# A change to a kernel

A Trainium2 kernel in Tile. Each change is traced through the code before it is run; then its result is given, and at the end why.

## The inputs

From the reference program:

~~~python
D_MODEL = 2048
BATCH = 1
SEQ = 256
DEPTH = 1
GLA_HEADS = 4
GLA_DK = D_MODEL // (2 * GLA_HEADS)
GLA_DV = D_MODEL // GLA_HEADS
GLA_RANK = 16
GLA_TAU = 16.0
GLA_CHUNK = 64
FOX_HEADS = 8
FOX_DH = 128
FOX_BLOCK = 128
D_FF = 5632
CONV_W = 3
PLE_DIM = 256
LN_EPS = 1e-5
RMS_EPS = 1e-6
ALPHA = (2 * DEPTH) ** 0.25
BETA = (8 * DEPTH) ** -0.25
GLA_QK = GLA_HEADS * GLA_DK
GLA_V = GLA_HEADS * GLA_DV
FOX_W = FOX_HEADS * FOX_DH
SPLITS = (GLA_QK, GLA_QK, GLA_V, GLA_V, GLA_RANK,
          FOX_W, FOX_W, FOX_W, FOX_HEADS,
          D_MODEL, D_MODEL)
N_IN = sum(SPLITS)
kernel_name = "hybrid_gla_fox_gated_merge_deepnorm"
_drawn_inputs = setup_inputs
def setup_inputs(seed: int = 0) -> dict:
    key = jax.random.key(seed)
    ks = jax.random.split(key, 24)
    f32 = jnp.float32
    def nrm(k, shape, scale):
        return jax.random.normal(k, shape, f32) * scale
    L = DEPTH
    return {
        "x": nrm(ks[0], (BATCH, SEQ, D_MODEL), 1.0),
        "p": nrm(ks[1], (DEPTH, BATCH, SEQ, PLE_DIM), 1.0),
        "w_in": nrm(ks[2], (L, D_MODEL, N_IN), D_MODEL ** -0.5),
        "w_gla_lr": nrm(ks[3], (L, GLA_RANK, GLA_QK), GLA_RANK ** -0.5),
        "b_gla_lr": nrm(ks[4], (L, GLA_QK), 0.1),
        "gla_norm_g": 1.0 + nrm(ks[5], (L, GLA_DV), 0.02),
        "b_forget": jax.random.uniform(ks[6], (L, FOX_HEADS), f32, 1.0, 5.0),
        "w_branch_gla": nrm(ks[7], (L, GLA_V, D_MODEL), GLA_V ** -0.5),
        "w_branch_fox": nrm(ks[8], (L, FOX_W, D_MODEL), FOX_W ** -0.5),
        "w_out": nrm(ks[9], (L, D_MODEL, D_MODEL), BETA * D_MODEL ** -0.5),
        "ln1_g": 1.0 + nrm(ks[10], (L, D_MODEL), 0.02),
        "ln1_b": nrm(ks[11], (L, D_MODEL), 0.02),
        "w_gate": nrm(ks[12], (L, D_MODEL, D_FF), D_MODEL ** -0.5),
        "w_up": nrm(ks[13], (L, D_MODEL, D_FF), D_MODEL ** -0.5),
        "conv_w": nrm(ks[14], (L, CONV_W, D_FF), CONV_W ** -0.5),
        "conv_b": nrm(ks[15], (L, D_FF), 0.02),
        "w_down": nrm(ks[16], (L, D_FF, D_MODEL), BETA * D_FF ** -0.5),
        "ln2_g": 1.0 + nrm(ks[17], (L, D_MODEL), 0.02),
        "ln2_b": nrm(ks[18], (L, D_MODEL), 0.02),
        "w_ple_gate": nrm(ks[19], (L, D_MODEL, D_MODEL), D_MODEL ** -0.5),
        "w_ple_proj": nrm(ks[20], (L, PLE_DIM, D_MODEL), BETA * PLE_DIM ** -0.5),
    }
def setup_inputs(seed=0):
    import zlib
    import numpy as np
    out = dict(_drawn_inputs(seed))
    spreads = {}
    factors = {'w_gla_lr': 3.426,
     'b_gla_lr': 8.0,
     'gla_norm_g': 8.0,
     'ln1_g': 2.847,
     'ln1_b': 2.868,
     'conv_b': 8.0,
     'ln2_g': 2.95,
     'ln2_b': 2.962}
    for name, (base, spread) in spreads.items():
        noise = np.random.default_rng([zlib.crc32(name.encode()), seed]).standard_normal(out[name].shape)
        drawn = base * np.exp(spread * noise) if base else spread * noise
        out[name] = __import__('jax').numpy.asarray(drawn.astype(out[name].dtype))
    for name, factor in factors.items():
        out[name] = (out[name] * factor).astype(out[name].dtype)
    return out
~~~

## The kernel

This version passes the check below. Parts that the changes do not touch are left out, as marked.

~~~python
from contextlib import ExitStack
import numpy as np
import concourse.bass as bass
import concourse.tile as tile
from concourse import mybir
from concourse._compat import with_exitstack
F32 = mybir.dt.float32
F32R = mybir.dt.float32r
BF16 = mybir.dt.bfloat16
U8 = mybir.dt.uint8
AF = mybir.ActivationFunctionType
ALU = mybir.AluOpType
AX = mybir.AxisListType
PSUM = bass.MemoryType.PSUM
DRAM = bass.MemoryType.DRAM
P = 128
D = 2048
S = 256
DFF = 5632
NF = DFF // P
H = 4
DK = 256
FH = 8
TAU = 16.0
ALPHA = 2 ** 0.25
LN_EPS = 1e-5
RMS_EPS = 1e-6
NEG = -1.0e30
NS = 1048
P_STAT = 5000
P_LN1 = (2000, 2000)
P_LN2 = (4000, 1000)
ZN_DVE = (0,)
AFF_DVE = (0, 2)
LN_ORDER = (1, 0, 3, 2)
GROWS = 96
PAD = 16
LPAD = 24
XSTAT = (*range(32, 64), *range(120, 136), *range(224, 284))
S8W = 2048
DN0 = 224
DNP = (1, 2, 4, 5, 7, 8, 10, 11, 13, 14, 16, 18)
DNW = (DNP, DNP[1:-1])
COMB0 = 6
LATE_LO = (137, 138)
PIN_LO = (270, 271)
WH = 1152
HSTEP = 48
OFF = dict(gq=0, gk=1024, gv=2048, gr=4096, glr=6144, fq=6160, fk=7184, fv=8208,
           ff=9232, ma=9240, mb=11288)
@with_exitstack
def tile_block(ctx: ExitStack, tc: tile.TileContext, wu, xw, wfv, wpp, xT_in, x_in, pT_in, wlr,
               chan, gnorm, lng, ident_in, mask_in, cmask_in, out):
    nc = tc.nc
    cst = ctx.enter_context(tc.tile_pool(name="cst", bufs=1))
    wide = ctx.enter_context(tc.tile_pool(name="wide", bufs=6))
    big = ctx.enter_context(tc.tile_pool(name="big", bufs=15))
    ring = ctx.enter_context(tc.tile_pool(name="ring", bufs=4))
    sm = ctx.enter_context(tc.tile_pool(name="sm", bufs=2))
    early = ctx.enter_context(ExitStack())
    ec = early.enter_context(tc.tile_pool(name="ec", bufs=1))
    pmm = ctx.enter_context(tc.tile_pool(name="pmm", bufs=6, space=PSUM))
    pmx = ctx.enter_context(tc.tile_pool(name="pmx", bufs=2, space=PSUM))
    dr = ctx.enter_context(tc.tile_pool(name="dr", bufs=1, space=DRAM))
    chn = cst.tile([P, chan.shape[1]], F32, name="chn")
    ident = cst.tile([P, P], F32, name="ident")
    mhalf = cst.tile([P, 1], F32, name="mhalf")
    st1 = [cst.tile([P, 4, 6], F32, name=f"st1{t}") for t in range(2)]
    st20 = cst.tile([P, 4, 6], F32, name="st20")
    pad = cst.tile([P, PAD], F32, name="pad")
    def s8(shape, dt=F32, name=None):
        t = big.tile([P, S8W], dt, tag="S8", name=name)
        n = int(np.prod(shape[1:]))
        t = t[:shape[0], :n]
        if len(shape) == 3:
            return t.rearrange("p (a b) -> p a b", b=shape[2])
        if len(shape) == 4:
            return t.rearrange("p (a b c) -> p a b c", b=shape[2], c=shape[3])
        return t
    def w_tile(tag, dt, name, u):
        if tag == "lo":
            return wide.tile([P, 1024], dt, tag=tag, name=name)
        o = 0 if u in XSTAT else HSTEP
        return wide.tile([P, WH], dt, tag=tag, name=name)[:, o:o + 1024]
    def t1(name):
        return sm.tile([P, 256], F32, tag="t1", bufs=6, name=name)
    def t2(name):
        return sm.tile([P, 512], F32, tag="t2", bufs=6, name=name)
    def mmtile(name):
        return pmm.tile([P, 512], F32, tag="mm", name=name)
    def mxtile(name):
        return pmx.tile([P, 512], F32, tag="mx", name=name)
    def copy(o, i, scale=1.0):
        nc.scalar.activation(o, i, AF.Copy, bias=0.0, scale=scale)
    ctx.enter_context(tc.manual_schedule(engines={mybir.EngineType.SP}))
    w0 = wide.tile([P, 1024], F32, tag="lo", name="w0")[:, 0:384]
    nc.scalar.dma_start(w0, xw[256 * P:640 * P].rearrange("(p n) -> p n", n=384))
    tc.keep_in_program_order(nc.scalar.preload_act_table_set("natural_log_exp_and_others"))
    warm = sm.tile([P, 512], BF16, tag="t1", bufs=6, name="warm")
    nc.vector.memset(warm, 0.0)
    pw_ = mmtile("warm_ps")
    for _ in range(8):
# ... lines 103 to 108 left out
    tsd = dr.tile([len(units7), P, 1024], F32, name="tsd")
    def prep_seven(u):
        low = ring.tile([P, 1024], F32, tag="raw", bufs=4, name=f"raw{u}")
        top = s8([P, 1536], name=f"top{u}")
        nc.sync.dma_start(low, wu[u, :, 0:1024])
        nc.sync.dma_start(top[:, 0:1024], tsd[tsi[u]])
        nc.sync.dma_start(top[:, 1024:1536], wu[u, :, 1536:2048])
        his, los, ts = [], [], []
        def split(hi, lo, b):
            copy(hi, b)
            nc.vector.tensor_tensor(lo, b, hi.bitcast(F32), ALU.subtract)
        def sevenths(h, b):
            t = s8([P, 2, 1024], F32R, name=f"ts{u}_{h}")
            split(t[:, 0, :], t[:, 1, :], b)
            ts.insert(0, t)
        for h, b in enumerate((top[:, 1024:1536], low)):
            hi = w_tile("hi", F32R, f"hi{u}_{h}", u)
            lo = w_tile("lo", F32R, f"lo{u}_{h}", u)
            n = b.shape[1]
            his.append(hi)
            los.append(lo)
            if h == 0:
                sums[u](hi[:, 512:1024], lo[:, 512:1024])
            split(hi[:, 0:n], lo[:, 0:n], b)
        pair = low.rearrange("p (a b) -> p a b", b=512)
        nc.vector.tensor_tensor(pair, pair, top[:, 512:1024].unsqueeze(1).broadcast_to([P, 2, 512]),
                                ALU.subtract)
        sevenths(1, top[:, 0:1024])
        sevenths(0, low)
        ready[u] = (his, los, ts)
    def prep():
        u = n_prep[0]
        n_prep[0] += 1
        if u in sums:
            prep_seven(u)
            return
        his, los = [], []
        for h in range(2):
            raw = ring.tile([P, 1024], F32, tag="raw", bufs=4, name=f"raw{u}_{h}")
            nc.sync.dma_start(raw, wu[u, :, h * 1024:(h + 1) * 1024])
            hi = w_tile("hi", F32R, f"hi{u}_{h}", u)
            c = nc.scalar.activation(hi, raw, AF.Copy, bias=0.0, scale=1.0)
            if h == 0 and u > DN0:
                tc.keep_in_program_order(c)
            lo = w_tile("lo", F32R, f"lo{u}_{h}", u)
            def rest(lo=lo, raw=raw, hi=hi):
                return nc.vector.tensor_tensor(lo, raw, hi.bitcast(F32), ALU.subtract)
            if u in LATE_LO:
                later.setdefault(u, []).append(rest)
            elif u in PIN_LO:
                tc.keep_in_program_order(rest())
            else:
                rest()
            his.append(hi)
            los.append(lo)
        ready[u] = (his, los)
    n_used = [0]
    NU = wu.shape[0]
    def unit(ahead=3):
        u = n_used[0]
        n_used[0] += 1
        while n_prep[0] < min(NU, u + ahead):
            prep()
        return ready.pop(u)
    xT = [s8([P, 4, 512], F32R, name=f"xT{g}") for g in range(4)]
    def load_x(g, k0, k1):
        for k in range(k0, k1, 2):
            e = slice(k, k + 2)
            raw = t2("xraw").rearrange("p (k t) -> p k t", t=S)
            nc.sync.dma_start(raw, xT_in[2 * g + k // 2].rearrange("p (k t) -> p k t", t=S))
            copy(xT[g][:, e, 0:256], raw)
            nc.vector.tensor_tensor(xT[g][:, e, 256:512], raw,
                                    xT[g][:, e, 0:256].bitcast(F32), ALU.subtract)
    c_blr, c_bf = 0, 8
    c_g1, c_b1, c_g2, c_b2 = 9, 25, 41, 57
    c_cw = 73
    c_cb = c_cw + 3 * NF
    mask = ec.tile([P, 8, 256], U8, name="mask")
    cmask = ec.tile([P, 256], F32, name="cmask")
    gnb = ec.tile([P, 512], F32, name="gnb")
    reset = ec.tile([P, 256], F32, name="reset")
    ones = ec.tile([P, P], F32R, name="ones")
    gSt = ec.tile([P, 256], F32R, name="gSt")
# ... lines 192 to 195 left out
    def load_consts():
        nc.sync.dma_start(ident, ident_in)
        nc.sync.dma_start(chn, chan)
        nc.sync.dma_start(cmask, cmask_in)
    def load_consts2():
        nc.sync.dma_start(gnb, gnorm.broadcast_to([P, 512]))
        for i in range(2):
            maskf = ring.tile([P, 4, 256], F32, tag="raw", bufs=4, name=f"maskf{i}")
            nc.sync.dma_start(maskf, mask_in[:, 8 * i:8 * i + 8, :].rearrange(
                "p (l t) n -> p l (t n)", t=2))
            nc.gpsimd.tensor_copy(mask[:, 4 * i:4 * i + 4, :], maskf)
    def w_unit(ps, hi, lo, act, kts, first, last, hoff=0):
        n = len(kts)
        for i, kt in enumerate(kts):
            a = act[kt // 4]
            w0 = (hoff + i) * P
            nc.tensor.matmul(ps, lhsT=hi[i // 8 if hoff == 0 else 0][:, w0 % 1024:w0 % 1024 + P],
                             rhs=a[:, kt % 4, :], start=first and i == 0, stop=False)
            nc.tensor.matmul(ps[:, 256:512],
                             lhsT=lo[i // 8 if hoff == 0 else 0][:, w0 % 1024:w0 % 1024 + P],
                             rhs=a[:, kt % 4, 0:256], start=False, stop=last and i == n - 1)
    def w_phase(ps, hi, lo, act, t, kts, part=slice(None)):
        p4 = ps.rearrange("p (s t n) -> p s t n", s=2, t=2)
        for kt in kts[part]:
            a = act[kt // 4][:, kt % 4, :]
            w = slice(kt % 8 * P, kt % 8 * P + P)
            nc.tensor.matmul(p4[:, :, t, :], lhsT=hi[kt // 8][:, w],
                             rhs=a.rearrange("p (s t n) -> p s t n", s=2, t=2)[:, :, t, :],
                             start=t == 0 and kt == kts[0], stop=False)
            if t == 1:
                nc.tensor.matmul(ps[:, 256:512], lhsT=lo[kt // 8][:, w], rhs=a[:, 0:256],
                                 start=False, stop=kt == kts[-1])
    def comb(ps, o, scale=1.0):
        tmp = t1("tmp")
        copy(tmp, ps[:, 256:512], scale)
        a = ps[:, 0:256]
        if len(o.shape) == 3:
            a, tmp = [v.rearrange("p (t n) -> p t n", t=2) for v in (a, tmp)]
        if scale == 1.0:
            nc.vector.tensor_tensor(o, a, tmp, ALU.add)
        else:
            nc.vector.scalar_tensor_tensor(o, a, scale, tmp, ALU.mult, ALU.add)
    def x_mm(banks, w, a, toks, first, last, cs=(0, 1), part=None):
        hi, lo = w
        for t in toks:
            ah = a[:, t * P:t * P + P]
            al = a[:, 256 + t * P:256 + t * P + P]
            for i, (x, v) in enumerate(((ah, hi), (ah, lo), (al, hi))):
                for c in cs:
                    bs = banks[t][c]
                    m = 512 // len(bs)
                    for j in range(len(bs)) if part is None else (part,):
                        o = c * 512 + j * m
                        nc.tensor.matmul(bs[j][:, 0:m], lhsT=x, rhs=v[:, o:o + m],
                                         start=first and i == 0, stop=last and i == 2)
    def seven(banks, ms, w, act, kt, first, last):
        (h0, h1), (l0, l1), ts = w
        a0, a1 = [act[k // 4][:, k % 4, :] for k in (kt, kt + 1)]
# ... lines 254 to 269 left out
    def x_sums(ae, ao, o):
        d = [o[:, i * P:i * P + P] for i in range(4)]
        a11, a21, a12, a22 = ae[:, 0:P], ae[:, P:256], ao[:, 0:P], ao[:, P:256]
        for dst, a, b, op in ((d[0], a21, a22, ALU.add), (d[1], d[0], a11, ALU.subtract),
                              (d[2], a21, a11, ALU.subtract), (d[3], a12, d[1], ALU.subtract)):
            nc.vector.tensor_tensor(dst, a, b, op)
    mixers = []
    def pull(n):
        for _ in range(n):
            while mixers:
                try:
                    next(mixers[0])
                    break
                except StopIteration:
                    mixers.pop(0)
    def x_half(name, act, K, evac, pulls=0, head=0, tail=0, mid=None, done=None, end=None,
               fine=False, ws=(), joined=None):
        ms = []
        banks = [[[mmtile(f"{name}_{t}{c}")] for c in range(2)] for t in range(2)]
        if fine:
            banks[1][1].append(mxtile(f"{name}_11b"))
        n = K // 2
        def mm(i, w, toks, cs=(0, 1), part=None):
            for j in range(2):
                kt = 2 * i + j
                x_mm(banks, (w[0][j], w[1][j]), act[kt // 4][:, kt % 4, :], toks,
                     kt == 0, kt == K - 1, cs, part)
        us = [unit() for _ in range(head)]
        for t in range(2):
            for i, w in enumerate(us):
                mm(i, w, (t,))
        for i in range(head, n - tail):
            if i in ws:
                if i == ws[0]:
                    ms.extend(mmtile(f"{name}m{j}") if j % 2 == 0 else mxtile(f"{name}m{j}")
                              for j in range(4))
                seven(banks, ms, unit(), act, 2 * i, i == ws[0], i == ws[-1])
                if i == ws[-1]:
                    joined(ms)
            else:
                mm(i, unit(), (0, 1))
            pull(pulls)
            if mid is not None and i in mid:
                mid[i]()
        us = [unit() for _ in range(tail)]
        def tail_mm(t, c, i):
            mm(n - tail + i, us[i], (t,), (c,))
            if i == tail - 1:
                evac(t, c, banks[t][c][0])
        if end is not None:
            end(tail_mm)
            return
        for t in range(2):
            for c in range(2):
                bs = banks[t][c]
                for j, ps in enumerate(bs):
                    for i, w in enumerate(us):
                        mm(n - tail + i, w, (t,), (c,), j)
                    if len(bs) == 1:
                        evac(t, c, ps)
                    else:
                        evac(t, c, ps[:, 0:256], (256 * j, 256 * j + 256))
            if done is not None:
                done(t)
    def log_sigmoid(z, o, m, n):
        az = t2("az")
        nc.scalar.activation(az[:m, :n], z, AF.Abs, bias=0.0, scale=1.0)
        nc.scalar.activation(az[:m, :n], az[:m, :n], AF.Exp, bias=0.0, scale=-1.0)
        nc.scalar.activation(az[:m, :n], az[:m, :n], AF.Ln, bias=1.0, scale=1.0)
        nc.vector.scalar_tensor_tensor(o, z, 0.0, az[:m, :n], ALU.min, ALU.subtract)
# ... lines 340 to 342 left out
    def fv_split(hi, lo, raw, e):
        copy(hi[:, e], raw)
        nc.vector.tensor_tensor(lo[:, e], raw, hi[:, e].bitcast(F32), ALU.subtract)
    def fv_places(u, h):
        return s8([P, NS], F32R, name=f"fvhi{u}_{h}"), s8([P, NS], F32R, name=f"fvlo{u}_{h}")
    def fv_prep(u, hs=(0, 1)):
        his, los = [], []
        for h in hs:
            raw = wide.tile([P, WH], F32, tag="hi", name=f"fvraw{u}_{h}")[:, 0:NS]
            hi, lo = fv_places(u, h)
            nc.sync.dma_start(raw, wfv[u, h])
            fv_split(hi, lo, raw, slice(0, NS))
            his.append(hi)
            los.append(lo)
        return his, los
# ... lines 358 to 360 left out
    w1 = wide.tile([P, 1024], F32, tag="lo", name="w1")[:, 0:920]
    nc.sync.dma_start(w1, xw[640 * P:].rearrange("(p n) -> p n", n=920))
    def x_split(k, x):
        xk = xT[0][:, k, :]
        copy(xk[:, 0:256], x)
        nc.vector.tensor_tensor(xk[:, 256:512], x, xk[:, 0:256].bitcast(F32), ALU.subtract)
# ... lines 367 to 376 left out
        hi, lo = fvu[u]
# ... lines 378 to 424 left out
    cd = dr.tile([FH, 256], F32, name="cd")
# ... lines 426 to 434 left out
    zl = sm.tile([FH, 1], F32, tag="zl", bufs=1, name="zl")
# ... lines 436 to 441 left out
    ct = sm.tile([P, 2 * FH], F32, tag="ct", bufs=1, name="ct")
    zc_ = ec.tile([FH, 256], F32, name="zc")
    nc.vector.tensor_copy(zc_, zf[:, :256])
    def fox_columns():
        pct = mxtile("pct")
        for t in range(2):
            nc.tensor.transpose(pct[:, 8 * t:8 * t + FH], zc_[:, t * P:t * P + P],
                                ident[:FH, :FH])
        copy(ct, pct[:, 0:2 * FH])
    gq, gk, gb = [s8([P, H, 512], name=n) for n in ("gq", "gk", "gb")]
    gt = sm.tile([P, H, 2, 1], F32, tag="gt", bufs=1, name="gt")
# ... lines 453 to 475 left out
    def gates_gen():
        for h in range(H):
            gla_gates(h)
            yield
        fox_columns()
    mixers.append(gates_gen())
    ofT = [s8([P, 4, 512], F32R, name=f"ofT{i}") for i in range(2)]
    def fox_gen():
        lgs, sts, ptss = {}, {}, {}
        halves = ((256, 128), (0, 256))
        def logits(h):
# ... lines 487 to 496 left out
            st = sts[h] = sm.tile([P, 8], F32, tag="fst", name="fst")
            nc.vector.tensor_reduce(st[:, 0:1], lg[:, 256:384], AX.X, ALU.max, negate=True)
            nc.vector.tensor_reduce(st[:, 1:2], lg[:, 0:256], AX.X, ALU.max, negate=True)
        def softmax(h):
            lg, st = lgs[h], sts.pop(h)
            for t, (o, n) in enumerate(halves):
                nc.scalar.activation(lg[:, o:o + n], lg[:, o:o + n], AF.Exp,
                                     bias=st[:, t:t + 1], scale=1.0,
                                     accum_out=st[:, 2 + t:3 + t])
            nc.vector.reciprocal(st[:, 4:6], st[:, 2:4])
            for t, (o, n) in enumerate(halves):
                nc.vector.tensor_scalar(lg[:, o:o + n], lg[:, o:o + n], st[:, 4 + t:5 + t],
                                        None, ALU.mult)
        def turn(h):
            lg = lgs.pop(h)
            pt = mxtile(f"pt{h}")
            for i, d in enumerate((1, 2, 0)):
                nc.tensor.transpose(pt[:, d * P:d * P + P], lg[:, i * P:i * P + P], ident)
            pts = ptss[h] = t2("pts")[:, 0:384]
            copy(pts, pt[:, 0:384])
        def values(h):
            pts = ptss.pop(h)
            po = mxtile(f"po{h}")
            nc.tensor.matmul(po[:, 0:256], lhsT=fv[:, 0, h * P:h * P + P], rhs=pts[:, 0:256],
                             start=True, stop=False)
            nc.tensor.matmul(po[:, 128:256], lhsT=fv[:, 1, h * P:h * P + P],
                             rhs=pts[:, 256:384], start=False, stop=True)
            dst = ofT[h // 4][:, h % 4, :]
            copy(dst[:, 0:256], po[:, 0:256])
            nc.vector.tensor_tensor(dst[:, 256:512], po[:, 0:256],
                                    dst[:, 0:256].bitcast(F32), ALU.subtract)
# ... lines 528 to 542 left out
    for nm, dst, sc in (("fq", fq, P ** -0.5), ("fk", fk, 1.0)):
# ... lines 544 to 554 left out
    for nm, dst, sc in (("q", gq, 1.0 / 16.0), ("k", gk, 1.0)):
# ... lines 556 to 568 left out
    def a_gen():
        it = 0
        for h in range(H):
            q, k, b = gq[:, h, :], gk[:, h, :], gb[:, h, :]
            A = at[h] = at_all[:, h, :]
# ... lines 574 to 579 left out
            phl = sm.tile([P, 2, 2, P], F32R, tag="t2", bufs=6, name="phl")
# ... lines 581 to 589 left out
            for lev in range(1, 9):
                L = 1 << lev
# ... lines 592 to 636 left out
    for nh in range(2):
        def ev_v(t, c, ps, nh=nh):
            copy(vg[2 * nh + c][:, 0, t, :], ps)
        x_half(f"gv{nh}", xT, 16, ev_v, pulls=2)
    for nh in range(2):
        def ev_r(t, c, ps, nh=nh):
            th = t2("th")
            nc.scalar.activation(th, ps, AF.Tanh, bias=0.0, scale=0.5)
            nc.vector.scalar_tensor_tensor(th, th, 1.0, ps, ALU.add, ALU.mult)
            nc.vector.scalar_tensor_tensor(vg[2 * nh + c][:, 1, t, :], th, 0.5, gnb,
                                           ALU.mult, ALU.mult)
        x_half(f"gr{nh}", xT, 16, ev_r, pulls=2)
    oT = [None] * H
    def o_gen():
        parts, ogs = {}, {}
        def split(h):
            vs = s8([P, 2, 2, 512], F32R, name=f"vs{h}")
            copy(vs[:, 0], vg[h][:, 0])
            nc.vector.tensor_tensor(vs[:, 1], vg[h][:, 0], vs[:, 0].bitcast(F32), ALU.subtract)
            ah, al = [sm.tile([P, 384], F32R, tag="t2", bufs=6, name=n) for n in ("ath", "atl")]
            copy(ah, at[h])
            nc.vector.tensor_tensor(al, at[h], ah.bitcast(F32), ALU.subtract)
            parts[h] = vs, ah, al
        def product(h):
            vs, ah, al = parts.pop(h)
            for t in range(2):
# ... lines 663 to 669 left out
                st = sm.tile([P, 2], F32, tag="gst", name="gst")
# ... lines 671 to 676 left out
                nc.vector.scalar_tensor_tensor(og, po, st[:, 1:2], vg[h][:, 1, t, :],
                                               ALU.mult, ALU.mult)
        def turn(h):
            oT[h] = s8([P, 4, 512], F32R, name=f"oT{h}")
            for t in range(2):
                og = ogs.pop((h, t))
                pt = mxtile(f"gt{h}_{t}")
                for i in range(4):
                    nc.tensor.transpose(pt[:, i * P:i * P + P], og[:, i * P:i * P + P], ident)
                split_T(pt, oT[h], t)
        for h in range(H):
# ... lines 688 to 693 left out
            yield
    def split_T(pt, dst, t):
        p3 = pt.rearrange("p (k t) -> p k t", t=P)
        hi = dst[:, :, t * P:t * P + P]
        copy(hi, p3)
        nc.vector.tensor_tensor(dst[:, :, 256 + t * P:256 + t * P + P], p3,
                                hi.bitcast(F32), ALU.subtract)
# ... lines 701 to 703 left out
        hi, lo = unit()
# ... lines 705 to 708 left out
        nc.scalar.activation(dst, dst, AF.Tanh, bias=0.0, scale=0.5)
# ... lines 710 to 713 left out
    late = ctx.enter_context(tc.tile_pool(name="late", bufs=1))
    late.tile([P, LPAD], F32, name="lpad")
    mT = [s8([P, 4, 512], F32R, name=f"mT{i}") for i in range(4)]
    fhl = None
    for n in range(16):
        hi, lo = unit()
# ... lines 720 to 724 left out
        j = n % 2
        w_unit(psb, fhl[0][j:j + 1], fhl[1][j:j + 1], ofT, range(8), True, True)
        ya = t1("ya")
        yb = t1("yb")
# ... lines 729 to 735 left out
        dst = mT[n // 4][:, n % 4, :]
        copy(dst[:, 0:256], ya, 0.5)
        nc.vector.scalar_tensor_tensor(dst[:, 256:512], ya, 0.5, dst[:, 0:256].bitcast(F32),
                                       ALU.mult, ALU.subtract)
    x1d = dr.tile([2, P, 2048], F32, name="x1d")
    ppd = dr.tile([2, P, 1024], F32, name="ppd")
    def ln_out(zs, stats, t, act_out, cg, cb, nm, prio):
        z = zs[t]
        mv = sm.tile([P, 8], F32, tag="mv", name="mv")
        with tc.high_priority(P_STAT):
            nc.vector.bn_aggr(mv[:, 0:2], stats[t])
            nc.vector.tensor_scalar(mv[:, 2:3], mv[:, 1:2], LN_EPS, None, ALU.add)
            nc.gpsimd.tensor_tensor(mv[:, 3:4], mv[:, 2:3], mhalf, ALU.pow)
            nc.vector.tensor_scalar(mv[:, 4:5], mv[:, 0:1], -1.0, mv[:, 3:4], ALU.mult, ALU.mult)
        with tc.high_priority(prio):
            for g in range(4):
                zc = z[:, g * 512:g * 512 + 512]
                if g in ZN_DVE:
                    nc.vector.tensor_scalar(zc, zc, mv[:, 0:1], mv[:, 3:4], ALU.subtract,
                                            ALU.mult)
                else:
                    nc.scalar.activation(zc, zc, AF.Identity, scale=mv[:, 3:4], bias=mv[:, 4:5])
                pt = mxtile(f"pt{nm}{t}{g}")
                for i in range(4):
                    nc.tensor.transpose(pt[:, i * P:i * P + P], zc[:, i * P:i * P + P], ident)
                y = t2("lny").rearrange("p (k t) -> p k t", t=P)
                for i in range(4):
                    kt = 4 * g + i
                    gc, bc = chn[:, cg + kt:cg + kt + 1], chn[:, cb + kt:cb + kt + 1]
                    src = pt[:, i * P:i * P + P]
                    if i % 2:
                        nc.scalar.activation(y[:, i, :], src, AF.Identity, scale=gc, bias=bc)
                    else:
                        nc.vector.tensor_scalar(y[:, i, :], src, gc, bc, ALU.mult, ALU.add)
                hi = act_out[g][:, :, t * P:t * P + P]
                copy(hi, y)
                nc.vector.tensor_tensor(act_out[g][:, :, 256 + t * P:256 + t * P + P], y,
                                        hi.bitcast(F32), ALU.subtract)
    def ln_steps(zs, stats, t, act_out, gb_, cg, cb, nm):
        z = zs[t]
        mv = sm.tile([P, 8], F32, tag="mv", name="mv")
        def stat():
            with tc.high_priority(P_STAT):
                nc.vector.bn_aggr(mv[:, 0:2], stats[t])
                nc.vector.tensor_scalar(mv[:, 2:3], mv[:, 1:2], LN_EPS, None, ALU.add)
                nc.gpsimd.tensor_tensor(mv[:, 3:4], mv[:, 2:3], mhalf, ALU.pow)
                nc.vector.tensor_scalar(mv[:, 4:5], mv[:, 0:1], -1.0, mv[:, 3:4],
                                        ALU.mult, ALU.mult)
        def norm(g, keep=lambda ins: None):
            e = slice(g * 512, g * 512 + 512)
            zc = z[:, e]
            with tc.high_priority(P_LN1[t]):
                if g in AFF_DVE:
                    keep(nc.vector.scalar_tensor_tensor(zc, zc, mv[:, 0:1], gb_[0][:, e],
                                                        ALU.subtract, ALU.mult))
                    nc.vector.scalar_tensor_tensor(zc, zc, mv[:, 3:4], gb_[1][:, e],
                                                   ALU.mult, ALU.add)
                else:
                    keep(nc.scalar.activation(zc, zc, AF.Identity, scale=mv[:, 3:4],
                                              bias=mv[:, 4:5]))
        def turn(g):
            zc = z[:, g * 512:g * 512 + 512]
            with tc.high_priority(P_LN1[t]):
                pt = mxtile(f"pt{nm}{t}{g}")
                for i in range(4):
                    nc.tensor.transpose(pt[:, i * P:i * P + P], zc[:, i * P:i * P + P], ident)
                if g in AFF_DVE:
                    split_T(pt, act_out[g], t)
                    return
                y = t2("lny").rearrange("p (k t) -> p k t", t=P)
                for i in range(4):
                    kt = 4 * g + i
                    gc, bc = chn[:, cg + kt:cg + kt + 1], chn[:, cb + kt:cb + kt + 1]
                    src = pt[:, i * P:i * P + P]
                    if i % 2 == 0:
                        nc.scalar.activation(y[:, i, :], src, AF.Identity, scale=gc, bias=bc)
                    else:
                        nc.vector.tensor_scalar(y[:, i, :], src, gc, bc, ALU.mult, ALU.add)
                hi = act_out[g][:, :, t * P:t * P + P]
                copy(hi, y)
                nc.vector.tensor_tensor(act_out[g][:, :, 256 + t * P:256 + t * P + P], y,
                                        hi.bitcast(F32), ALU.subtract)
        return stat, norm, turn
    def residual(name, act, K, zs, stats, mid, done=None, end=None, ws=((), ())):
        for nh in range(2):
            def zp(t, c, nh=nh):
                g = 2 * nh + c
                return zs[t][:, g * 512:g * 512 + 512]
            def ev(t, c, ps, nh=nh, zp=zp):
                zc = zp(t, c)
                with tc.high_priority(P_STAT):
                    if ws[nh]:
                        nc.vector.tensor_tensor(zc, zc, ps, ALU.add)
                    else:
                        nc.vector.scalar_tensor_tensor(zc, zc, ALPHA, ps, ALU.mult, ALU.add)
                    nc.vector.bn_stats(stats[t][:, 2 * nh + c, :], zc)
            def joined(ms, zp=zp):
                p1, p5, p7, p6 = ms
                u = t2("ju")
                def onto(t, c, p):
                    with tc.high_priority(P_STAT):
                        nc.vector.scalar_tensor_tensor(zp(t, c), zp(t, c), ALPHA, p, ALU.mult,
                                                       ALU.add)
                def plus(o, a, p):
                    with tc.high_priority(P_STAT):
                        nc.vector.tensor_tensor(o, a, p, ALU.add)
                with tc.high_priority(P_STAT):
                    tc.keep_in_program_order(nc.scalar.activation(u, p1, AF.Copy, bias=0.0,
                                                                  scale=1.0))
                    tc.keep_in_program_order(nc.vector.scalar_tensor_tensor(
                        zp(0, 0), zp(0, 0), ALPHA, p1, ALU.mult, ALU.add))
                plus(u, u, p6)
                onto(0, 1, u)
                plus(u, u, p7)
                onto(1, 0, u)
                plus(u, u, p5)
                onto(1, 1, u)
                plus(zp(0, 1), zp(0, 1), p5)
            x_half(f"{name}{nh}", act, K, ev, tail=2 if nh == 1 else 0, mid=mid[nh],
                   done=done if nh == 1 else None, end=end if nh == 1 else None, ws=ws[nh],
                   joined=joined)
    def affine(zs, gb_, after, gs=range(4)):
        for t in range(2):
            for g in gs:
                zc = zs[t][:, g * 512:g * 512 + 512]
                for b, op in zip(gb_, (ALU.mult, ALU.add)):
                    tc.keep_in_program_order(nc.vector.tensor_tensor(
                        zc, zc, b[:, g * 512:g * 512 + 512], op))
                    yield
            after(t)
    def load_gain(li):
        gb_ = [s8([P, 2048], name=f"lnb{li}{i}") for i in range(2)]
        for i in range(2):
            nc.sync.dma_start(gb_[i], lng[2 * li + i].broadcast_to([P, 2048]))
        return gb_
    def ple_prep(half):
        w = [s8([P, 2048], F32R, name=f"pw{half}{i}") for i in range(2)]
        pt_ = s8([P, 2, 512], F32R, name=f"pTs{half}")
        pTs = [pt_[:, k, :] for k in range(2)]
        for k in range(2):
            raw = ring.tile([P, 1024], F32, tag="raw", bufs=4, name=f"praw{half}{k}")
            nc.sync.dma_start(raw, wpp[half, :, k * 1024:k * 1024 + 1024])
            o = slice(k * 1024, k * 1024 + 1024)
            copy(w[0][:, o], raw)
            nc.vector.tensor_tensor(w[1][:, o], raw, w[0][:, o].bitcast(F32), ALU.subtract)
        pT = t2("pTr").rearrange("p (k t) -> p k t", t=S)
        nc.sync.dma_start(pT, pT_in)
        for k in range(2):
            copy(pTs[k][:, 0:256], pT[:, k, :])
            nc.vector.tensor_tensor(pTs[k][:, 256:512], pT[:, k, :],
                                    pTs[k][:, 0:256].bitcast(F32), ALU.subtract)
        return w, pTs
    def ple_proj(half, w, pTs):
        banks = [[[mmtile(f"pp{half}{t}{c}")] for c in range(2)] for t in range(2)]
        for k in range(2):
            o = slice(k * 1024, k * 1024 + 1024)
            x_mm(banks, (w[0][:, o], w[1][:, o]), pTs[k], (0, 1), k == 0, k == 1)
        return banks
    z1 = [s8([P, 2048], name=f"z1{t}") for t in range(2)]
    gain = [None, None]
    def mid1(t):
        nc.sync.dma_start(z1[t], x_in[t])
    def mid1g():
        gain[0] = load_gain(0)
    x1T = [s8([P, 4, 512], F32R, name=f"x1T{g}") for g in range(4)]
    pq, first = [], []
    def end1(tail_mm):
        with tc.manual_schedule(engines={mybir.EngineType.PE}):
            pb = [[[mmtile(f"pp0{t}{c}")] for c in range(2)] for t in range(2)]
            ps, us = [], []
            def proj(k, t):
                o = slice(k * 1024, k * 1024 + 1024)
                w, pTs = pq[0]
                x_mm(pb, (w[0][:, o], w[1][:, o]), pTs[k], (t,), k == 0, k == 1)
            def put(t):
                for c in range(2):
                    o = t2("ppo")
                    tc.keep_in_program_order(nc.scalar.activation(
                        o, pb[t][c][0], AF.Copy, bias=0.0, scale=1.0))
                    nc.gpsimd.dma_start(ppd[t, :, c * 512:c * 512 + 512], o)
            kts = [4 * g + i for g in LN_ORDER for i in range(4)]
            def phase0(i):
                us.append(unit(3 - i))
                ps.append(mmtile(("psg0", "psu0", "psg1")[i]))
                w_phase(ps[i], *us[i], x1T, 0, kts)
            def phase1(j):
                for i in range(3):
                    w_phase(ps[i], *us[i], x1T, 1, kts, slice(4 * j, 4 * j + 4))
# ... lines 924 to 926 left out
            G = LN_ORDER
# ... lines 928 to 946 left out
            u1, u2 = LATE_LO
            def low(u, i):
                with tc.high_priority(P_LN1[1]):
                    keep(later[u][i]())
# ... lines 951 to 979 left out
    hT = [None] * 11
    hsd = dr.tile([len(DNP), P, 2, 512], F32, name="hsd")
    before = [None]
    def h_sums(i):
        j = DNP.index(i)
        def load(h, l):
            nc.gpsimd.dma_start(h.bitcast(F32), hsd[j, :, 0, :])
            nc.gpsimd.dma_start(l.bitcast(F32), hsd[j, :, 1, :])
        return load
    for nh in range(2):
        for i in DNW[nh]:
            sums[DN0 + nh * (NF // 2) + i] = h_sums(i)
    def lt(shape, dt, name):
        return late.tile(shape, dt, name=name)
    def gate_up(name):
        if first:
            return first.pop(0)
        hi, lo = unit()
        ps = mmtile(name)
        w_unit(ps, hi, lo, x1T, range(16), True, True)
        return ps
    def combine(u):
        c = s8([P, 2048], name=f"comb{u}")
        nc.sync.dma_start(c[:, 0:1536], wu[u, :, 512:2048])
        yield
        for o in (512, 1024):
            nc.vector.tensor_tensor(c[:, o:o + 512], c[:, o:o + 512], c[:, o - 512:o], ALU.subtract)
        nc.gpsimd.dma_start(tsd[tsi[u]], c[:, 512:1536])
    combs = []
    for n in range(NF):
# ... lines 1010 to 1029 left out
        nc.scalar.activation(y, y, AF.Gelu_apprx_tanh, bias=0.0, scale=1.0)
# ... lines 1031 to 1037 left out
        if n % 2 == 1 and n // 2 in DNP:
            sf = t2("hs")
            x_sums(before[0], y, sf)
            for i, nm in enumerate(("hsh", "hsl")):
                sp = sm.tile([P, 512], F32R, tag="t2", bufs=6, name=nm)
# ... lines 1043 to 1045 left out
                else:
                    nc.vector.tensor_tensor(sp, sf, sh.bitcast(F32), ALU.subtract)
                nc.gpsimd.dma_start(hsd[DNP.index(n // 2), :, i, :], sp.bitcast(F32))
        before[0] = y
        if n >= 4:
            pull(1)
    z2 = [s8([P, 2048], name=f"z2{t}") for t in range(2)]
    st2 = [st20, sm.tile([P, 4, 6], F32, tag="st2", bufs=1, name="st21")]
    def mid2(t):
        nc.sync.dma_start(z2[t], x1d[t])
    def mid2a():
        gain[1] = load_gain(1)
    def mid2b():
        pq.append(ple_prep(1))
    x2T = [s8([P, 4, 512], F32R, name=f"x2T{g}") for g in range(4)]
    pb, pq = [], []
    def done2(t):
        if t == 1:
            pb.extend(ple_proj(1, *pq[0]))
        ln_out(z2, st2, t, x2T, c_g2, c_b2, "l2", P_LN2[t])
    residual("dn", hT, NF, z2, st2, ({16: lambda: mid2(0), 17: lambda: mid2(1)}, {8: mid2a, NF // 2 - 5: mid2b}), done2, ws=DNW)
    pp = [s8([P, 2, 1024], name=f"ppk{i}") for i in range(2)]
    for t in range(2):
        for c in range(2):
            copy(pp[1][:, t, c * 512:c * 512 + 512], pb[t][c][0])
    mixers.append(affine(z2, gain[1], lambda t: None))
    def mid3():
        for t in range(2):
            nc.sync.dma_start(pp[0][:, t, :], ppd[t])
    for nh in range(2):
        def ev_o(t, c, ps, ab=(0, 512), nh=nh):
            th = t2("tho")
            r = t2("res")
            e = slice(*ab)
            w = slice(c * 512 + ab[0], c * 512 + ab[1])
            o = slice(nh * 1024 + w.start, nh * 1024 + w.stop)
            nc.scalar.activation(th[:, e], ps, AF.Tanh, bias=0.0, scale=0.5)
            nc.vector.scalar_tensor_tensor(th[:, e], th[:, e], 1.0, pp[nh][:, t, w],
                                           ALU.add, ALU.mult)
            nc.vector.scalar_tensor_tensor(r[:, e], th[:, e], 0.5, z2[t][:, o],
                                           ALU.mult, ALU.add)
            nc.sync.dma_start(out[t, :, o], r[:, e])
        x_half(f"pg{nh}", x2T, 16, ev_o, pulls=3, head=2 if nh == 0 else 0,
               tail=2 if nh == 1 else 0, mid={4: mid3} if nh == 0 else None,
               fine=nh == 1)
    assert n_used[0] == NU, (n_used[0], NU)
def _wst(w):
    k, n = w.shape
    kt, nt = k // P, n // P
    per = 2048 // (kt * P)
    a = w.reshape(kt, P, nt // per, per, P).transpose(2, 1, 3, 0, 4)
    return a.reshape(nt // per, P, 2048)
def _xst(w):
    k, n = w.shape
    a = w.reshape(k // 256, 2, P, n // 1024, 1024).transpose(3, 0, 2, 1, 4)
    return a.reshape((k // 256) * (n // 1024), P, 2048)
def _swap(a, ps):
    a = a.reshape(-1, P, 4, 512)
    for n in ps:
        a[n] = a[n][:, [2, 0, 1, 3]]
    return a.reshape(-1, P, 2048)
def _fold(a):
    return np.concatenate([a[:P], a[P:][::-1]], 0)
def _chan(v):
    return v.reshape(-1, P).T
def _layout(i):
# ... lines 1112 to 1139 left out
    for lev in range(1, 8):
        L = 1 << lev
# ... lines 1142 to 1153 left out
def kernel(**inputs):
# ... lines 1155 to 1160 left out
    for name, a in host.items():
        a = np.ascontiguousarray(a)
        arrays[f"in_{name}_dram"] = a
        args.append(nc.dram_tensor(f"in_{name}_dram", a.shape, mybir.dt.from_np(a.dtype),
                                   kind="ExternalInput").ap())
    o = nc.dram_tensor("out_0_dram", (2, P, D), F32, kind="ExternalOutput").ap()
# ... lines 1167 to 1171 left out
~~~

## The check

Each version is built for the chip and then run in the instruction-level simulator with its race detector on. The run must end, and the outputs must be finite and agree with the reference within bounds. A version can fail by a data race, a semaphore race, a deadlock, NaN or inf, wrong values, a read of memory that it has not written, or a refusal by the build. The simulator fills memory that was never written with NaN and refuses most reads of bytes that still belong to an earlier tile. Tile gives a tile its slot at its first write; tiles of one tag take their slots in the order in which the code first writes them, while other ready work may be reordered; a deadlock over slots is found when the kernel is built.

## Change 1, to the kernel above

~~~diff
--- before.py
+++ after.py
@@ -43,6 +43,8 @@
 DNW = (DNP, DNP[1:-1])
 COMB0 = 6
 LATE_LO = (137, 138)
+APART = (269, 270)
+PIN = ()
 PIN_LO = (270, 271)
 WH = 1152
 HSTEP = 48
@@ -136,24 +138,30 @@
         sevenths(1, top[:, 0:1024])
         sevenths(0, low)
         ready[u] = (his, los, ts)
-    def prep():
+    def prep(later_lo=False):
         u = n_prep[0]
         n_prep[0] += 1
         if u in sums:
             prep_seven(u)
             return
-        his, los = [], []
+        his, los, rests = [], [], []
         for h in range(2):
             raw = ring.tile([P, 1024], F32, tag="raw", bufs=4, name=f"raw{u}_{h}")
             nc.sync.dma_start(raw, wu[u, :, h * 1024:(h + 1) * 1024])
-            hi = w_tile("hi", F32R, f"hi{u}_{h}", u)
+            if u in APART:
+                both = s8([P, 2, 1024], F32R, name=f"hl{u}_{h}")
+                hi, lo = both[:, 0, :], both[:, 1, :]
+            else:
+                hi = w_tile("hi", F32R, f"hi{u}_{h}", u)
+                lo = w_tile("lo", F32R, f"lo{u}_{h}", u)
             c = nc.scalar.activation(hi, raw, AF.Copy, bias=0.0, scale=1.0)
             if h == 0 and u > DN0:
                 tc.keep_in_program_order(c)
-            lo = w_tile("lo", F32R, f"lo{u}_{h}", u)
             def rest(lo=lo, raw=raw, hi=hi):
                 return nc.vector.tensor_tensor(lo, raw, hi.bitcast(F32), ALU.subtract)
-            if u in LATE_LO:
+            if later_lo:
+                rests.append(rest)
+            elif u in LATE_LO:
                 later.setdefault(u, []).append(rest)
             elif u in PIN_LO:
                 tc.keep_in_program_order(rest())
@@ -162,6 +170,7 @@
             his.append(hi)
             los.append(lo)
         ready[u] = (his, los)
+        return rests
     n_used = [0]
     NU = wu.shape[0]
     def unit(ahead=3):
@@ -283,7 +292,7 @@
                 except StopIteration:
                     mixers.pop(0)
     def x_half(name, act, K, evac, pulls=0, head=0, tail=0, mid=None, done=None, end=None,
-               fine=False, ws=(), joined=None):
+               fine=False, ws=(), joined=None, begin=None):
         ms = []
         banks = [[[mmtile(f"{name}_{t}{c}")] for c in range(2)] for t in range(2)]
         if fine:
@@ -294,10 +303,9 @@
                 kt = 2 * i + j
                 x_mm(banks, (w[0][j], w[1][j]), act[kt // 4][:, kt % 4, :], toks,
                      kt == 0, kt == K - 1, cs, part)
-        us = [unit() for _ in range(head)]
-        for t in range(2):
-            for i, w in enumerate(us):
-                mm(i, w, (t,))
+        us = [unit(2) for _ in range(head)]
+        if begin is not None:
+            begin(lambda i, t: mm(i, us[i], (t,)))
         for i in range(head, n - tail):
             if i in ws:
                 if i == ws[0]:
@@ -739,38 +747,45 @@
                                        ALU.mult, ALU.subtract)
     x1d = dr.tile([2, P, 2048], F32, name="x1d")
     ppd = dr.tile([2, P, 1024], F32, name="ppd")
-    def ln_out(zs, stats, t, act_out, cg, cb, nm, prio):
+    def ln_parts(zs, stats, t, act_out, cg, cb, nm):
         z = zs[t]
         mv = sm.tile([P, 8], F32, tag="mv", name="mv")
-        with tc.high_priority(P_STAT):
+        pts, ys = {}, {}
+        def stat0():
             nc.vector.bn_aggr(mv[:, 0:2], stats[t])
             nc.vector.tensor_scalar(mv[:, 2:3], mv[:, 1:2], LN_EPS, None, ALU.add)
             nc.gpsimd.tensor_tensor(mv[:, 3:4], mv[:, 2:3], mhalf, ALU.pow)
+        def stat1():
             nc.vector.tensor_scalar(mv[:, 4:5], mv[:, 0:1], -1.0, mv[:, 3:4], ALU.mult, ALU.mult)
-        with tc.high_priority(prio):
-            for g in range(4):
-                zc = z[:, g * 512:g * 512 + 512]
-                if g in ZN_DVE:
-                    nc.vector.tensor_scalar(zc, zc, mv[:, 0:1], mv[:, 3:4], ALU.subtract,
-                                            ALU.mult)
+        def norm(g):
+            zc = z[:, g * 512:g * 512 + 512]
+            if g in ZN_DVE:
+                nc.vector.tensor_scalar(zc, zc, mv[:, 0:1], mv[:, 3:4], ALU.subtract, ALU.mult)
+            else:
+                nc.scalar.activation(zc, zc, AF.Identity, scale=mv[:, 3:4], bias=mv[:, 4:5])
+        def turn(g):
+            pts[g] = mxtile(f"pt{nm}{t}{g}")
+            for i in range(4):
+                o = g * 512 + i * P
+                nc.tensor.transpose(pts[g][:, i * P:i * P + P], z[:, o:o + P], ident)
+        def scale(g, half):
+            if g not in ys:
+                ys[g] = t2("lny").rearrange("p (k t) -> p k t", t=P)
+            for i in range(half, 4, 2):
+                kt = 4 * g + i
+                gc, bc = chn[:, cg + kt:cg + kt + 1], chn[:, cb + kt:cb + kt + 1]
+                src = pts[g][:, i * P:i * P + P]
+                if half:
+                    nc.scalar.activation(ys[g][:, i, :], src, AF.Identity, scale=gc, bias=bc)
                 else:
-                    nc.scalar.activation(zc, zc, AF.Identity, scale=mv[:, 3:4], bias=mv[:, 4:5])
-                pt = mxtile(f"pt{nm}{t}{g}")
-                for i in range(4):
-                    nc.tensor.transpose(pt[:, i * P:i * P + P], zc[:, i * P:i * P + P], ident)
-                y = t2("lny").rearrange("p (k t) -> p k t", t=P)
-                for i in range(4):
-                    kt = 4 * g + i
-                    gc, bc = chn[:, cg + kt:cg + kt + 1], chn[:, cb + kt:cb + kt + 1]
-                    src = pt[:, i * P:i * P + P]
-                    if i % 2:
-                        nc.scalar.activation(y[:, i, :], src, AF.Identity, scale=gc, bias=bc)
-                    else:
-                        nc.vector.tensor_scalar(y[:, i, :], src, gc, bc, ALU.mult, ALU.add)
-                hi = act_out[g][:, :, t * P:t * P + P]
-                copy(hi, y)
-                nc.vector.tensor_tensor(act_out[g][:, :, 256 + t * P:256 + t * P + P], y,
-                                        hi.bitcast(F32), ALU.subtract)
+                    nc.vector.tensor_scalar(ys[g][:, i, :], src, gc, bc, ALU.mult, ALU.add)
+        def high(g):
+            copy(act_out[g][:, :, t * P:t * P + P], ys[g])
+        def low(g):
+            hi = act_out[g][:, :, t * P:t * P + P]
+            nc.vector.tensor_tensor(act_out[g][:, :, 256 + t * P:256 + t * P + P], ys[g],
+                                    hi.bitcast(F32), ALU.subtract)
+        return stat0, stat1, norm, turn, scale, high, low
     def ln_steps(zs, stats, t, act_out, gb_, cg, cb, nm):
         z = zs[t]
         mv = sm.tile([P, 8], F32, tag="mv", name="mv")
@@ -885,12 +900,6 @@
             nc.vector.tensor_tensor(pTs[k][:, 256:512], pT[:, k, :],
                                     pTs[k][:, 0:256].bitcast(F32), ALU.subtract)
         return w, pTs
-    def ple_proj(half, w, pTs):
-        banks = [[[mmtile(f"pp{half}{t}{c}")] for c in range(2)] for t in range(2)]
-        for k in range(2):
-            o = slice(k * 1024, k * 1024 + 1024)
-            x_mm(banks, (w[0][:, o], w[1][:, o]), pTs[k], (0, 1), k == 0, k == 1)
-        return banks
     z1 = [s8([P, 2048], name=f"z1{t}") for t in range(2)]
     gain = [None, None]
     def mid1(t):
@@ -1059,15 +1068,84 @@
         pq.append(ple_prep(1))
     x2T = [s8([P, 4, 512], F32R, name=f"x2T{g}") for g in range(4)]
     pb, pq = [], []
-    def done2(t):
-        if t == 1:
-            pb.extend(ple_proj(1, *pq[0]))
-        ln_out(z2, st2, t, x2T, c_g2, c_b2, "l2", P_LN2[t])
-    residual("dn", hT, NF, z2, st2, ({16: lambda: mid2(0), 17: lambda: mid2(1)}, {8: mid2a, NF // 2 - 5: mid2b}), done2, ws=DNW)
-    pp = [s8([P, 2, 1024], name=f"ppk{i}") for i in range(2)]
-    for t in range(2):
+    border = ExitStack()
+    parts = []
+    def end2(tail_mm):
+        E = mybir.EngineType
+        border.enter_context(tc.manual_schedule(engines={E.PE, E.Activation, E.DVE}))
+        parts.extend(ln_parts(z2, st2, t, x2T, c_g2, c_b2, "l2") for t in range(2))
+        stat0, stat0b, norm0, turn0, scale0, high0, low0 = parts[0]
+        stat1, stat1b, norm1, turn1, scale1, high1, low1 = parts[1]
+        for i in range(2):
+            tail_mm(0, 0, i)
+        rests = prep(True)
+        rests[0]()
+        for i in range(2):
+            tail_mm(0, 1, i)
+        stat0()
+        stat0b()
+        for g in range(4):
+            norm0(g)
+        for i in range(2):
+            tail_mm(1, 0, i)
+        rests[1]()
+        for i in range(2):
+            tail_mm(1, 1, i)
+        w, pTs = pq[0]
+        pb.extend([[mmtile(f"pp1{t}{c}")] for c in range(2)] for t in range(2))
+        def proj(k, t):
+            o = slice(k * 1024, k * 1024 + 1024)
+            x_mm(pb, (w[0][:, o], w[1][:, o]), pTs[k], (t,), k == 0, k == 1)
+        turn0(0)
+        proj(0, 0)
+        scale0(0, 1)
+        high0(0)
+        scale0(0, 0)
+        stat1()
+        low0(0)
+        stat1b()
+        norm1(0)
+        turn0(1)
+        proj(0, 1)
+        scale0(1, 1)
+        high0(1)
+        norm1(1)
+        scale0(1, 0)
+        turn0(2)
+        proj(1, 0)
+        scale0(2, 1)
+        high0(2)
+        norm1(2)
+        scale0(2, 0)
+        low0(1)
+        turn0(3)
+        proj(1, 1)
+        scale0(3, 1)
+        high0(3)
+        norm1(3)
+        scale0(3, 0)
+        low0(2)
+        low0(3)
+    def put(t):
         for c in range(2):
             copy(pp[1][:, t, c * 512:c * 512 + 512], pb[t][c][0])
+    def begin3(mm):
+        stat, statb, norm, turn, scale, high, low = parts[1]
+        for g, (i, t) in enumerate(((0, 0), (1, 0), (0, 1), (1, 1))):
+            if g < 2:
+                put(g)
+            turn(g)
+            scale(g, 1)
+            high(g)
+            scale(g, 0)
+            if g > 0:
+                low(g - 1)
+            if g == 3:
+                low(g)
+            mm(i, t)
+        border.close()
+    residual("dn", hT, NF, z2, st2, ({16: lambda: mid2(0), 17: lambda: mid2(1)}, {8: mid2a, NF // 2 - 5: mid2b}), end=end2, ws=DNW)
+    pp = [s8([P, 2, 1024], name=f"ppk{i}") for i in range(2)]
     mixers.append(affine(z2, gain[1], lambda t: None))
     def mid3():
         for t in range(2):
@@ -1087,7 +1165,7 @@
             nc.sync.dma_start(out[t, :, o], r[:, e])
         x_half(f"pg{nh}", x2T, 16, ev_o, pulls=3, head=2 if nh == 0 else 0,
                tail=2 if nh == 1 else 0, mid={4: mid3} if nh == 0 else None,
-               fine=nh == 1)
+               fine=nh == 1, begin=begin3 if nh == 0 else None)
     assert n_used[0] == NU, (n_used[0], NU)
 def _wst(w):
     k, n = w.shape
~~~

### Trace

1. The hunks, in order.
- Constants: `APART = (269, 270)` is new, and `PIN` is unused.
- `prep`: units 269 and 270 put hi and lo in one tag "S8" tile per half. `later_lo` returns the subtractions unissued.
- `x_half`: gains `begin`. The head units use `unit(2)`, and their matmuls are issued only by `begin`.
- `ln_out` becomes `ln_parts`, seven closures over `mv`, `pts` (tag "mx") and `ys` (tag "t2").
- `ple_proj` is removed.
- `done2` becomes `end2`, `put` and `begin3`, with PE, ACT and DVE in manual order over PSUM tags "mm" and "mx".
- The `pg0` call passes `begin3`.

2. Unit numbering. `DN0` is 224 and dn takes 22 units per half, so dn1 is 246..267, pg0 is 268..275 and pg1 is 276..283. The dn1 tail units are 266 and 267. `unit()` at 267 prepares up to `n_prep` = 270, so 269 is prepared before `end2`. `prep(True)` then takes 270. In pg0, `unit(2)` at 268 and 269 wants 270 and 271, and `n_prep` is already 271, so it prepares nothing. At 270 the default call prepares 271 and 272. The numbering holds, and the two `rests` of 270 are both called. `sums` covers 248..262 in dn1, so 270 never enters `prep_seven`.

3. Does tag "S8" with 15 slots jam? At `end2` the live tiles are z2 (2), gain (2), pw plus pTs (3), the two tiles of 269 and the two of 270: 11. The four x2T tiles bring it to 15, exactly full. `pp[1]` is first written in `put(0)`, whose code follows `proj(1, 1)`, the last reader of the three projection tiles. That gives 13, then 14 with `pp[0]`. No slot cycle shows.

4. Tag "mm" with 6 banks. The dn1 banks are 4, and the two `ms` banks are released after `joined`. `proj(0, 0)` first writes two pb banks, and `proj(0, 1)` two more. The evacuations of dn1 precede both on DVE. In `begin3`, pb holds 4 and `mm(0, 0)` opens `banks[0]`: 6. `mm(0, 1)` at g = 2 opens `banks[1]`, after `put(0)` and `put(1)` have read all four pb banks. This closes.

5. Tag "mx" with 2 banks. `turn0(0)` and `turn0(1)` take both. `turn0(2)` needs `pts[0]` read by `scale0(0, 1)` and `scale0(0, 0)`, both earlier in code. `turn0(3)` needs `scale0(1, 0)`, which on DVE comes after `norm1(0)`. That depends on `stat1` and `stat1b`, whose pow runs on GpSimd, with SBUF operands only. Nothing in that chain waits on `turn0(3)`. In `begin3` each `turn(g)` follows scales issued earlier. No cycle.

6. Head matmuls. `mm(i, t)` reads `act[kt // 4]` with kt = 0..3 for i = 0, 1, so only `x2T[0]`. For t = 0 it needs `high0(0)` and `low0(0)`, both in `end2`. For t = 1, at g = 2, it needs `high(0)` at g = 0 and `low(0)` at g = 1. `start` falls on i = 0, the first for each t. Later units read x2T[1..3]. `low0(1)`, `low0(2)` and `low0(3)` are issued, and so are `low(1)` at g = 2 and `low(2)`, `low(3)` at g = 3. The set of closures called is complete.

7. Is each piece of `ys[g]` written before it is read? `scale(g, half)` runs `for i in range(half, 4, 2)`. With half = 1 it writes i = 1, 3 on ACT, and with half = 0 it writes i = 0, 2 on DVE. `high(g)` is `copy(act_out[g][:, :, t * P:t * P + P], ys[g])`, which reads all four i, 512 columns. The order in `end2` is `scale0(0, 1)`, `high0(0)`, `scale0(0, 0)`. When `high0(0)` is traced, only columns 128..255 and 384..511 of `ys[0]` have a writer. Columns 0..127 and 256..383 have none.

8. Could a dependency turn this round? Dependencies follow the order of the code: the copy comes before the DVE write, so the edge is write-after-read, and `scale0(0, 0)` waits for the copy. ACT is in manual order here as well. Its queue is strict FIFO per the Trainium skill's page on PSUM, and the copy stands right behind the i = 1, 3 activations. No schedule lets the i = 0, 2 values reach that copy.

9. What do those columns hold? `ys[g]` is a fresh `t2("lny")` tile from tag "t2" with 6 slots, used long before by `ppo`, `hs`, `hsh`, `pTr`, `ju` and others. The slot passes to the new tile at its first write, by `scale0(0, 1)`. The unwritten halves still carry an earlier tile's bytes, or never-written ones. Either way the read is not of data this tile wrote.

10. Does it recur? g = 1: `scale0(1, 1)`, `high0(1)`, then `norm1(1)`, `scale0(1, 0)`. g = 2 and g = 3 have the same form. `begin3` runs `scale(g, 1)`, `high(g)`, `scale(g, 0)` for each g. All eight tiles are read half written. The removed `ln_out` ran all four i before `copy(hi, y)`.

11. If the read were allowed, `low(g)` would subtract the stale hi from the right y, so hi + lo would still sum to about y if hi were finite. With NaN in the bytes it would be NaN. That effect comes only after the read itself.

12. The remaining operands. `put` reads `pp`, bound before `begin3` is called. PSUM sources are read only by ACT and DVE, with one PSUM tensor input each. hi270 is written by ACT before `rests[0]()` reads it. `affine` on z2 is pulled only after `begin3`, past all transposes. `border.close()` ends the manual region before i = 2. These close.

13. Weighing. Slots, banks and unit counts hold by the printed lines, so no build failure is found. The early `high` is certain on every schedule, and first met at `high0(0)`. The forecast is a refused read of bytes of the "lny" tile that were not written by it.

Verdict before the run: it reads memory that it has not written, or goes out of bounds (chance of passing: 4 in 100).

### Result

The version read memory that it had not written, or went out of bounds.

~~~text
RuntimeError: Attempt to read data for sbuf tensor lny_14834 (id: 2327) accessed memory that's potentially conflicting with
  - hsl_12333 (line 1051, id: 1900)
~~~

## Trying a fix

Steps 7, 9 and 10 found this fault. The refused tile lny_14834 is a `ys[g]`; hsl_12333 is the earlier "t2" tile, reported at line 1051, whose bytes `high` met in the unwritten columns. All eight half-0 scales must precede their copies, in `end2` and `begin3`.

~~~diff
--- before.py
+++ after.py
@@ -1100,6 +1100,6 @@
         proj(0, 0)
         scale0(0, 1)
+        scale0(0, 0)
         high0(0)
-        scale0(0, 0)
         stat1()
         low0(0)
@@ -1109,20 +1109,20 @@
         proj(0, 1)
         scale0(1, 1)
+        scale0(1, 0)
         high0(1)
         norm1(1)
-        scale0(1, 0)
         turn0(2)
         proj(1, 0)
         scale0(2, 1)
+        scale0(2, 0)
         high0(2)
         norm1(2)
-        scale0(2, 0)
         low0(1)
         turn0(3)
         proj(1, 1)
         scale0(3, 1)
+        scale0(3, 0)
         high0(3)
         norm1(3)
-        scale0(3, 0)
         low0(2)
         low0(3)
@@ -1137,6 +1137,6 @@
             turn(g)
             scale(g, 1)
+            scale(g, 0)
             high(g)
-            scale(g, 0)
             if g > 0:
                 low(g - 1)
~~~

Each copy now follows both writers of its four column blocks. The order within ACT, DVE and PE is unchanged; only a wait of ACT on DVE is added. The longest such wait runs through `norm1(0)` and `stat1`, which need only earlier work, so no cycle appears. Tag "S8" peaks at 15 of 15 tiles and "mm" at 6 of 6 banks. A fault hidden behind the refused read remains the main risk. Chance of passing: 84 in 100.

The patched version passed the check.

The run confirms that no copy meets another tile's bytes any more and that no deadlock follows; it does not test each hunk alone, and the patched version was not run on a chip. The patch cures the fault. "only a wait of ACT on DVE is added": the opposite wait, of `scale(g, 0)` on the copy, also goes, so the four `scale(g, 0)` calls per token half, two DVE writes each, no longer wait for `high`.

## Why change 1 failed

The rule is that Tile takes dependencies from the order of the code: outside a run-time loop or a critical section, a writer called after a reader becomes write-after-read and cannot supply that reader. In `ln_out` the copy followed the whole loop over i, so the rule worked for it.

That the refused tile is the t = 0, g = 0 one is likely; its name gives no g.

A chip would be harmed: by the code, the copy reads stale bytes and makes wrong high halves. `low` subtracts that same hi from the finished y, so finite leftovers would be largely made up, at lower accuracy because `x_mm` has no product of al with lo. The size of the loss was not run.

The trace in hindsight. The forecast before the run was right. Step 7 decided it, and step 8 rightly shows that the order of the queues cannot rescue the copy. Of the two cases in step 9, the first, an earlier tile's bytes, is what the message reports.

Step 12, "`put` reads `pp`": it writes `pp[1]` and reads `pb`; `pp` is bound before `begin3` is called all the same.

The patched version keeps the slots, banks and unit counts of the change, so its pass supports the conclusion of steps 2 to 6 that nothing jams there.

To carry over. When a block is split into closures that are then interleaved by hand, check for each closure that reads a tile that the writers of all the bytes it needs are called before it, since Tile takes dependencies from the order of the code and turns a late writer into write-after-read.
